# A change to a kernel

A Trainium2 kernel in raw Bass for eight cores. Each change is traced through the code before it is run; then its result is given, and at the end why.

## The inputs

From the reference program:

~~~python
D_MODEL = 1024
BATCH = 1
SEQ = 512
DEPTH = 1
CHUNK = 64
MIX_W = D_MODEL
GLA_HEADS = 4
GLA_DV = MIX_W // 2 // GLA_HEADS
GLA_DK = GLA_DV // 2
GLA_QK_W = GLA_HEADS * GLA_DK
GLA_V_W = GLA_HEADS * GLA_DV
GLA_RANK = 16
GLA_GATE_NORM = 16.0
ATT_HEADS = 8
ATT_DH = (MIX_W - GLA_V_W) // ATT_HEADS
ATT_W = ATT_HEADS * ATT_DH
BAND_CHUNKS = 8
BAND = (BAND_CHUNKS + 1) * CHUNK
REL_CLIP = 128
PEER_HEADS = 8
N_KEYS = 128
N_EXPERTS = N_KEYS * N_KEYS
PEER_DK = 256
PEER_TOPK = 16
PEER_BLOCK = 128
PLE_DIM = 256
RMS_EPS = 1e-6
SPLIT_SIZES = (GLA_QK_W, GLA_QK_W, GLA_V_W, GLA_RANK, GLA_V_W, ATT_W, ATT_W, ATT_W)
SPLIT_POINTS = tuple(int(v) for v in np.cumsum(SPLIT_SIZES)[:-1])
IN_W = sum(SPLIT_SIZES)
kernel_name = 'hybrid_gla_bandattn_peer_ple'
_drawn_inputs = setup_inputs
def setup_inputs(seed: int = 0) -> dict:
    key = jax.random.key(seed)
    ks = jax.random.split(key, 20)
    nrm = jax.random.normal
    D = D_MODEL
    return {
        'x': nrm(ks[0], (BATCH, SEQ, D), jnp.float32),
        'p': nrm(ks[1], (DEPTH, BATCH, SEQ, PLE_DIM), jnp.float32),
        'norm_mix': 1.0 + 0.02 * nrm(ks[2], (DEPTH, D), jnp.float32),
        'w_in': nrm(ks[3], (DEPTH, D, IN_W), jnp.float32) * D ** -0.5,
        'gla_gate_w2': nrm(ks[4], (DEPTH, GLA_RANK, GLA_QK_W), jnp.float32) * GLA_RANK ** -0.5,
        'gla_gate_b': 0.1 * nrm(ks[5], (DEPTH, GLA_QK_W), jnp.float32),
        'gla_head_norm': 1.0 + 0.02 * nrm(ks[6], (DEPTH, GLA_DV), jnp.float32),
        'rel_bias': 0.1 * nrm(ks[7], (DEPTH, ATT_HEADS, 2 * REL_CLIP + 1), jnp.float32),
        'w_out': nrm(ks[8], (DEPTH, MIX_W, D), jnp.float32) * MIX_W ** -0.5,
        'norm_ffn': 1.0 + 0.02 * nrm(ks[9], (DEPTH, D), jnp.float32),
        'peer_wq': nrm(ks[10], (DEPTH, D, PEER_HEADS * PEER_DK), jnp.float32) * D ** -0.5,
        'peer_subkeys': nrm(ks[11], (DEPTH, PEER_HEADS, 2, N_KEYS, PEER_DK // 2), jnp.float32) * (PEER_DK // 2) ** -0.5,
        'peer_u': nrm(ks[12], (DEPTH, N_EXPERTS, D), jnp.float32) * D ** -0.5,
        'peer_v': nrm(ks[13], (DEPTH, N_EXPERTS, D), jnp.float32) * PEER_HEADS ** -0.5,
        'norm_ple': 1.0 + 0.02 * nrm(ks[14], (DEPTH, D), jnp.float32),
        'w_ple_gate': nrm(ks[15], (DEPTH, D, D), jnp.float32) * D ** -0.5,
        'w_ple': nrm(ks[16], (DEPTH, PLE_DIM, D), jnp.float32) * PLE_DIM ** -0.5,
        'final_norm': 1.0 + 0.02 * nrm(ks[17], (D,), jnp.float32),
    }
def setup_inputs(seed=0):
    import zlib
    import numpy as np
    out = dict(_drawn_inputs(seed))
    spreads = {}
    factors = {'gla_head_norm': 3.385,
     'rel_bias': 4.03,
     'norm_ple': 193.778,
     'final_norm': 23.755,
     'norm_ffn': 3.591}
    for name, (base, spread) in spreads.items():
        noise = np.random.default_rng([zlib.crc32(name.encode()), seed]).standard_normal(out[name].shape)
        drawn = base * np.exp(spread * noise) if base else spread * noise
        out[name] = __import__('jax').numpy.asarray(drawn.astype(out[name].dtype))
    for name, factor in factors.items():
        out[name] = (out[name] * factor).astype(out[name].dtype)
    return out
~~~

## The kernel

This version passes the check below. Parts that the changes do not touch are left out, as marked.

~~~python
import numpy as np
import concourse.bass as bass
from concourse import mybir
F32 = mybir.dt.float32
F32R = mybir.dt.float32r
I32 = mybir.dt.int32
U32 = mybir.dt.uint32
ALU = mybir.AluOpType
ACT = mybir.ActivationFunctionType
AX = mybir.AxisListType
P = 128
CORES = 8
SEQ, D = 512, 1024
NT, ND = SEQ // P, D // P
CHUNK = 64
OWN = SEQ - CHUNK
GLA_HEADS, GLA_DK, GLA_DV, RANK = 4, 64, 128, 16
QK_W, V_W = GLA_HEADS * GLA_DK, GLA_HEADS * GLA_DV
NP = GLA_HEADS // 2
ATT_HEADS, ATT_DH = 8, 64
ATT_W = ATT_HEADS * ATT_DH
HP = ATT_HEADS // 2
REL_CLIP = 128
NEAR = REL_CLIP + CHUNK
FAR = SEQ - NEAR
MID = CHUNK // 2
NEG = -1e30
EPS = 1e-6
GATE_NORM = 16.0
PH, NKEYS, TOPK, DK = 8, 128, 16, 128
N_EXPERTS = NKEYS * NKEYS
ROUNDS = PH // 2
PAIRS = ROUNDS * TOPK
PLE = 256
KE = PLE // P
LOWEST = -3.0e38
CAND = [(a, TOPK // (a + 1)) for a in range(TOPK)]
NCAND = sum(n for _, n in CAND)
UC = 256
U_GK, U_GQ, U_AK, U_AQ, U_GV, U_OG, U_AV = 0, 1, (2, 4), (3, 5), 6, 8, 10
U_OUT, U_WQ, U_GATE = 12, 16, 24
N_UNITS = 28
RAW, SPLIT = 4, 3
LAST = N_UNITS - 1
BY_POOL = {3, 7, 9, 11, 13, 15, 17, 18, 19, 20, 21, 23}
LENT, BY_SEQ = 14, range(U_WQ, U_WQ + 2)
BY_PARTS = U_WQ
BY_VALUES, BY_MIXED, BY_KEYS = range(U_WQ + 2, U_WQ + 4), range(U_GATE, U_GATE + 2), range(U_GATE + 2, U_GATE + 3)
G_MIX, G_FFN, G_PLE, G_FINAL = 0, ND, 2 * ND, 3 * ND
FOUND = TOPK // 2
RING, DIAGS, H_ROW = 6, 4, 3
PARTED = 2
PSUM_RING = 6
WARM = 4
class Banks:
    def __init__(self, nc, banks):
        self.banks = banks
        self.full = [nc.alloc_semaphore(f"bank_full{b}") for b in range(len(banks))]
        self.free = [nc.alloc_semaphore(f"bank_free{b}") for b in range(len(banks))]
        self.jobs, self.uses, self.next = {}, [0] * len(banks), 0
    def plan(self, names, ring):
        for name in names:
            b = self.next % ring
            self.jobs[name] = (b, self.uses[b])
            self.uses[b] += 1
            self.next = b + 1
    def all_read(self, b):
        return self.free[b], self.uses[b]
    def at(self, name):
        return self.banks[self.jobs[name][0]]
    def is_free(self, name):
        b, n = self.jobs[name]
        return self.free[b], n
    def is_full(self, name):
        b, n = self.jobs[name]
        return self.full[b], n + 1
    def was_read(self, name):
        b, n = self.jobs[name]
        return self.free[b], n + 1
    def made(self, name):
        return self.full[self.jobs[name][0]], 1
    def read(self, name):
        return self.free[self.jobs[name][0]], 1
class Chain:
    def __init__(self, eng, sem):
        self.eng, self.sem, self.n = eng, sem, 0
    def step(self, ins):
        self.n += 1
        ins.then_inc(self.sem, 1)
    def wait(self, n=None):
        self.eng.wait_ge(self.sem, self.n if n is None else n)
def build(nc, ins, out):
# ... lines 93 to 95 left out
    arena = nc.alloc_sbuf_tensor("arena", [P, (end - base - 64) // 4], F32)
    cursor = [base]
    def room(kib):
        at = cursor[0]
        cursor[0] += int(kib * 1024)
        assert cursor[0] <= end, cursor[0] - end
        return at
    def at(name, shape, offset, dt=F32):
        return nc.alloc_sbuf_tensor_at(name, shape, dt, offset=offset)
    def own(name, shape, dt=F32):
        n = 4
        for s in shape[1:]:
            n *= s
        return at(name, shape, room((n + 31) // 32 * 32 / 1024), dt)
    KB = 1024
    a = room(48)
    XH, XL = at("xg_t_high", [P, ND, SEQ], a, F32R), at("xg_t_low", [P, ND, SEQ], a + 16 * KB, F32R)
    XT, VG, VA = at("x_t", [P, ND, SEQ], a + 32 * KB), \
        at("gla_values", [P, NT, V_W], a + 32 * KB), at("att_values", [P, NT, ATT_W], a + 40 * KB)
    KH = at("att_k_high", [P, HP, SEQ], a + 40 * KB, F32R)
# ... lines 116 to 118 left out
    XR = [at(f"x_rows{t}", [P, D], b + (0, 4, 12, 16)[t] * KB) for t in range(NT)]
    KT, KL, PT = at("att_k_t", [P, HP, SEQ], b), at("att_k_low", [P, HP, SEQ], b, F32R), at("att_p_t", [P, HP, SEQ], b)
    KG, XF = at("gla_k_t", [P, NP, SEQ], b + 8 * KB), at("xf", [P, D], b + 8 * KB)
    OT = at("out_t", [P, ND, CHUNK], b + 8 * KB)
    L, AT = at("log_part", [P, NP, SEQ], b + 12 * KB), at("gla_scores_t", [P, GLA_HEADS, NT * CHUNK], b + 12 * KB)
    hit = at("hit", [P, FOUND, NCAND], b + 12 * KB)
    G = at("log_gates", [P, NP, SEQ], b + 16 * KB)
    HF, HG = at("h_final_t", [P, ND, CHUNK], b + 16 * KB), at("h_final_gained_t", [P, ND, CHUNK], b + 18 * KB)
    c = room(16)
    BIAS, keys_t = at("bias", [P, HP, SEQ], c), at("keys_t", [P, 2 * PH, NKEYS], c)
    S = at("att_scores", [P, HP, SEQ], c + 8 * KB)
    mask = at("valid", [P, SEQ], c + 8 * KB)
    GLR = at("glr_t", [P, SEQ], c + 10 * KB)
# ... lines 132 to 135 left out
    Z = [at(f"ple_gate{j}", [P, 2, CHUNK], c + (8 + j) * KB) for j in range(2)]
    value = at("ple_value_t", [P, ND, CHUNK], c + 12 * KB)
    XI, HS = at("x_own_t", [P, ND, CHUNK], c + 14 * KB), at("h_final_squares_t", [P, ND, CHUNK], c + 14 * KB)
# ... lines 139 to 160 left out
    M2 = own("mixed_split", [P, ND, 2 * CHUNK], F32R)
    HT = at("h_gained_t", [P, ND, CHUNK], cursor[0])
    RD = at("rstd_diag", [P, NT, P], cursor[0])
    MT = own("mixed_t", [P, ND, CHUNK])
    parted_at = cursor[0]
    RB = own("rstd_rows", [P, SEQ])
    QC = own("own_sums", [P, NP, 2, CHUNK])
    QG, Q2 = own("gla_q", [P, NP, CHUNK]), own("gla_q_scaled", [P, NP, 2, CHUNK])
    XO = own("x_own_gained_t", [P, ND, CHUNK])
    XI_IN = at("x_own_t_in", [P, ND, CHUNK], cursor[0])
    QL = at("att_q_low", [P, HP, P], cursor[0], F32R)
    QBD = own("att_q_blocks", [P, HP, P])
    rm_at = cursor[0]
    QH = at("att_q_high", [P, HP, P], rm_at, F32R)
# ... lines 175 to 178 left out
    SG, SQ = own("silu_gate", [P, QK_W]), own("gla_squares", [P, QK_W])
    R2 = [own("halves01", [P, 2 * UC]), at("halves23", [P, 2 * UC], silu_at)]
    R = [R2[j // 2][:, j % 2 * UC:(j % 2 + 1) * UC] for j in range(4)]
# ... lines 182 to 197 left out
    bank = [nc.alloc_psum_tensor(f"bank{j}", [P, SEQ], F32) for j in range(8)]
    acc = bank[PSUM_RING:]
    ps = Banks(nc, bank)
# ... lines 201 to 219 left out
    s_hi, s_gate_hi, s_lo_pool, s_lo_dve = sem("weights_high"), sem("gate_weights_high"), sem("weights_low_pool"), sem("weights_low_dve")
# ... lines 221 to 229 left out
    s_sq, s_mt, s_mh, s_m2 = sem("gla_squared"), sem("gla_out_steps"), sem("mixed_high"), sem("mixed_split_made")
# ... lines 231 to 235 left out
    s_dot, s_gelu, s_diag, s_val = sem("acts_made"), sem("gelu_made"), sem("diag_made"), sem("rows_added")
    s_acc_a, s_acc_d, s_ht = sem("experts_added_act"), sem("experts_added_dve"), sem("h_transposed")
    s_gm, s_hf, s_hs, s_hg = sem("ple_gated"), sem("h_final"), sem("h_final_squared"), \
        sem("h_final_gained")
    s_table, s_final, s_out, s_stored = sem("tables_in"), sem("final_rstd_made"), sem("out_made"), sem("out_stored")
    def low_done(n):
        mine = [k for k in range(n + 1) if (k in BY_POOL) == (n in BY_POOL)]
        return (s_lo_pool if n in BY_POOL else s_lo_dve), len(mine)
    def slot(n):
        for i, n0 in enumerate((LENT, LAST, *BY_SEQ)):
            if n == n0:
                return SPLIT + i
        return (n - 1 if n == LENT + 1 else n) % SPLIT
    places = (*BY_KEYS, *BY_VALUES, *BY_MIXED, LAST, BY_PARTS)
    in_ring = [n for n in range(N_UNITS) if n not in places]
    def raw_slot(n):
        return RAW + places.index(n) if n in places else in_ring.index(n) % RAW
    def raw_parts(n):
        if n == BY_PARTS:
            return [(slice(i * ND // 2, (i + 1) * ND // 2), raw[raw_slot(n)][i][:]) for i in range(2)]
        return [(slice(0, ND), raw[raw_slot(n)][:])]
    def before(n, where):
        return max((k for k in range(n) if where(k) == where(n)), default=None)
    def raw_ready(n):
        return s_raw[raw_slot(n)], 16 * len(raw_parts(n)) * sum(raw_slot(k) == raw_slot(n) for k in range(n + 1))
# ... lines 261 to 266 left out
    def buffer(k):
        o = parts.index("wo0")
        return k - o if o <= k < o + 6 else k % 2
    def was_folded(k):
        o = parts.index("wo0")
        return (s_hmade, (k - o) // 2 + 1) if o <= k < o + 4 else ps.is_full(folds[k])
    tok = [slice(t * P, (t + 1) * P) for t in range(NT)]
    with nc.Block() as block:
# ... lines 275 to 296 left out
            def x_t(d):
                sp.dma_start(XT[:, d, :], ins["x_t"][:, d * SEQ:(d + 1) * SEQ]).then_inc(s_xt[d], 16)
            def first(i):
                sp.dma_start(raw[0][:, 2 * i:2 * i + 2, :].rearrange("p k n -> p (k n)"),
                             ins["weights"][0, :, 2 * i * UC:2 * (i + 1) * UC]).then_inc(s_raw[0] if i == 3 else s_raw0[i], 16)
# ... lines 302 to 347 left out
        def _(pool):
            nc.gpsimd.memset(ident[:], 0.0).then_inc(s_const, 1)
            pool.wait_ge(s_const, 1)
            nc.gpsimd.affine_select(out=ident[:], in_=ident[:], compare_op=ALU.not_equal, fill=1.0, base=0,
                                    pattern=[[-1, P]], channel_multiplier=1).then_inc(s_const, 1)
            pool.wait_ge(s_const, 2)
            nc.gpsimd.affine_select(out=dup[:], in_=ident[:], compare_op=ALU.not_equal, fill=1.0, base=CHUNK,
                                    pattern=[[-1, P]], channel_multiplier=1).then_inc(s_const, 1)
            pool.wait_ge(s_const, 3)
            nc.gpsimd.affine_select(out=dup[:], in_=dup[:], compare_op=ALU.not_equal, fill=1.0, base=-CHUNK,
                                    pattern=[[-1, P]], channel_multiplier=1).then_inc(s_const, 1)
            nc.gpsimd.memset(causal_f[:], 1.0).then_inc(s_const, 1)
            pool.wait_ge(s_const, 5)
            nc.gpsimd.affine_select(out=causal_f[:], in_=causal_f[:], compare_op=ALU.is_ge, fill=0.0, base=CHUNK,
                                    pattern=[[1, CHUNK]], channel_multiplier=-1).then_inc(s_const, 1)
            nc.gpsimd.memset(QBD[:], 0.0).then_inc(s_const, 1)
            nc.gpsimd.iota(iota[:], [[1, NCAND]], base=0, channel_multiplier=0,
                           allow_small_or_imprecise_dtypes=True).then_inc(s_iota, 1)
            def low(n):
                pool.wait_ge(s_hi, n + 1)
                s = slot(n)
                nc.gpsimd.tensor_tensor(wl[s][:], raw[raw_slot(n)][:], wh[s][:].bitcast(F32), ALU.subtract)\
                    .then_inc(s_lo_pool, 1)
            pool.wait_ge(s_gain, 16)
            for d in range(ND):
                pool.wait_ge(s_xt[d], 16)
                nc.gpsimd.tensor_scalar(XO[:, d, :], XT[:, d, OWN:SEQ], gain_t[:, G_FFN + d:G_FFN + d + 1], None, ALU.mult)\
                    .then_inc(s_xo, 1)
            low(3)
            pool.wait_ge(s_bias, 48)
            for h in range(HP):
                nc.gpsimd.tensor_scalar(BIAS[:, h, 0:FAR], mask[:, 0:FAR], bias_far[:, h:h + 1], None, ALU.add)\
                    .then_inc(s_biased, 1)
                nc.gpsimd.tensor_tensor(BIAS[:, h, FAR:SEQ], BIAS[:, h, FAR:SEQ], mask[:, FAR:SEQ], ALU.add)\
                    .then_inc(s_biased, 1)
            for n in sorted(BY_POOL):
                if U_AK[1] < n < U_WQ + 2:
                    low(n)
            pool.wait_ge(s_xi, 16)
            pool.wait_ge(*ps.is_full("wo2"))
            nc.gpsimd.tensor_copy(XI[:], XI_IN[:]).then_inc(s_xi_moved, 1)
            low(U_WQ + 2)
            for j in range(PAIRS):
                if j == 0:
                    pool.wait_ge(*ps.is_full(("wq", 0, 1)))
                if j < 3 or j % FOUND == 0:
                    pool.wait_ge(s_idx, j + 1 if j < 2 else j // FOUND * FOUND + FOUND)
                if j == H_ROW:
                    pool.wait_ge(s_h0_used, 1)
                    for g in range(2):
                        pool.wait_ge(*ps.was_read(f"gain{g}"))
                if RING - len(BY_VALUES) <= j < RING:
                    pool.wait_ge(*low_done(BY_VALUES[j - RING]))
                elif j >= RING:
                    pool.wait_ge(s_val, j - RING + 1)
                if j < PAIRS - PARTED:
                    nc.gpsimd.indirect_dma_start(row[j % RING][:], None, ins["uv"], bass.IndirectOffsetOnAxis(
                        ap=expert[:, j:j + 1], axis=0)).then_inc(s_row[j % RING], 16)
                for n, after in ((U_WQ + 3, RING - 3), (U_WQ + 4, RING - 1), (U_WQ + 5, TOPK - 4), (U_WQ + 7, 2 * TOPK - 4)):
                    if j == after:
                        low(n)
            pool.wait_ge(s_last_idx, 2)
            for part in range(2):
                for k in range(PARTED):
                    j = PAIRS - PARTED + k
                    nc.gpsimd.indirect_dma_start(
                        row[j % RING][:, part * D:(part + 1) * D], None, ins["uv"].rearrange("e (h d) -> (e h) d", h=2),
                        bass.IndirectOffsetOnAxis(ap=last_parts[:, part * PARTED + k:part * PARTED + k + 1], axis=0))\
                        .then_inc(s_row[j % RING] if part else s_last_u[k], 16)
            for d in range(ND):
                if d % 2 == 0:
                    pool.wait_ge(s_hf, d // 2 + 1)
                nc.gpsimd.tensor_scalar(HG[:, d, :], HF[:, d, :], gain_t[:, G_FINAL + d:G_FINAL + d + 1], None, ALU.mult)\
                    .then_inc(s_hg, 1)
        @block.tensor
        def _(pe):
            mm = nc.tensor.matmul
            def columns(name, n, half):
                pe.wait_ge(*low_done(n))
                pe.wait_ge(*ps.is_free(name))
                o, s, col = ps.at(name)[:], slot(n), slice(half * P, (half + 1) * P)
                for d in range(ND):
                    mm(o, wh[s][:, d, col], XH[:, d, :], start=(d == 0), stop=False)
                    mm(o, wh[s][:, d, col], XL[:, d, :], start=False, stop=False)
                    last = mm(o, wl[s][:, d, col], XH[:, d, :], start=False, stop=(d == ND - 1))
                last.then_inc(*ps.made(name))
            def rows(name, n, t):
                pe.wait_ge(*low_done(n))
                pe.wait_ge(*ps.is_free(name))
                o, s = ps.at(name)[:, 0:UC], slot(n)
                for d in range(ND):
                    mm(o, XH[:, d, tok[t]], wh[s][:, d, :], start=(d == 0), stop=False)
                    mm(o, XH[:, d, tok[t]], wl[s][:, d, :], start=False, stop=False)
                    last = mm(o, XL[:, d, tok[t]], wh[s][:, d, :], start=False, stop=(d == ND - 1))
                last.then_inc(*ps.made(name))
            def halves(name, n, split, first=0, end=ND):
                if first == 0:
                    pe.wait_ge(*low_done(n))
                    pe.wait_ge(*ps.is_free(name))
                o, s = ps.at(name)[:, 0:UC], slot(n)
                for d in range(first, end):
                    mm(o, split[:, d, :], wh[s][:, d, :], start=(d == 0), stop=False)
                    last = mm(o, split[:, d, :], wl[s][:, d, :], start=False, stop=(d == ND - 1))
                if end == ND:
                    last.then_inc(*ps.made(name))
            def fold_t(name, k, part0=0, free=True):
                pe.wait_ge(*ps.was_read(parts[k]))
                if free:
                    pe.wait_ge(*ps.is_free(name))
                for i in range(2):
                    last = mm(ps.at(name)[:, (part0 + i) * CHUNK:(part0 + i + 1) * CHUNK], R[buffer(k)][:, i * P:(i + 1) * P],
                              dup[:, 0:CHUNK], start=True, stop=True)
                return last
# ... lines 461 to 560 left out
            for t in range(NT):
                rows(("av", 1, t), U_AV + 1, t)
            pe.wait_ge(*ps.is_free("pv"))
            for h in range(HP):
                if h % 2 == 0:
                    for t in range(NT):
                        pe.wait_ge(*ps.was_read(("av", h // 2, t)))
                pe.wait_ge(*ps.was_read(("p_t", h)))
                for t in range(NT):
                    last = mm(ps.at("pv")[:, h * P:(h + 1) * P], VA[:, t, h * P:(h + 1) * P], PT[:, h, tok[t]],
                              start=(t == 0), stop=(t == NT - 1))
            last.then_inc(*ps.made("pv"))
            def add_t(k):
                fold_t(f"wo{k}_t", 5 + k).then_inc(*ps.made(f"wo{k}_t"))
            pe.wait_ge(s_m2, 1)
            halves("wo0", U_OUT, M2, 0, GLA_HEADS)
            halves("wo1", U_OUT + 1, M2, 0, GLA_HEADS)
            halves("wo2", U_OUT + 2, M2, 0, GLA_HEADS // 2)
            pe.wait_ge(s_m2, 2)
            halves("wo0", U_OUT, M2, GLA_HEADS)
            halves("wo1", U_OUT + 1, M2, GLA_HEADS)
            add_t(0)
            halves("wo2", U_OUT + 2, M2, GLA_HEADS // 2)
            add_t(1)
            halves("wo3", U_OUT + 3, M2, 0, ND // 2)
            add_t(2)
# ... lines 587 to 598 left out
            def query_t(r):
                for half in range(2):
                    name = ("q_t", r, half)
                    fold_t(name, 9 + 2 * r + half).then_inc(*ps.made(name))
            def key_scores(r):
                pe.wait_ge(*ps.is_free(("sc", r)))
                for half in range(2):
                    pe.wait_ge(*ps.was_read(("q_t", r, half)))
                    for side in range(2):
                        last = mm(ps.at(("sc", r))[half * CHUNK:(half + 1) * CHUNK, side * NKEYS:(side + 1) * NKEYS],
                                  QT[:, 2 * half + side, :], keys_t[:, 2 * (half * ROUNDS + r) + side, :],
                                  start=True, stop=True)
                last.then_inc(*ps.made(("sc", r)))
            def embed():
                pe.wait_ge(*ps.is_free("value"))
                for d in range(ND):
                    for k in range(KE):
                        last = mm(ps.at("value")[:, d * CHUNK:(d + 1) * CHUNK], w_emb[k][:, d * P:(d + 1) * P], p_t[:, k, :],
                                  start=(k == 0), stop=(k == KE - 1))
                last.then_inc(*ps.made("value"))
            def query(r, half):
                halves(("wq", r, half), U_WQ + 2 * r + half, X2)
# ... lines 621 to 671 left out
            def squares(k):
                if k == 0:
                    pe.wait_ge(*ps.is_free("final"))
                pe.wait_ge(s_hs, k + 1)
                for d in (2 * k, 2 * k + 1):
                    last = mm(ps.at("final")[:, 0:CHUNK], ones[:, 0:P], HS[:, d, :], start=(d == 0), stop=(d == ND - 1))
                if k == 3:
                    last.then_inc(*ps.made("final"))
            def fold_gate(k):
                fold_t(f"g{k}_t", 17 + k).then_inc(*ps.made(f"g{k}_t"))
# ... lines 682 to 698 left out
        def _(act):
            A = nc.scalar.activation
            def high(n, part=None):
                act.wait_ge(*raw_ready(n))
                if n in BY_SEQ:
                    act.wait_ge(*ps.is_full(("av", 1, NT - 1)))
                elif n == LENT:
                    act.wait_ge(*ps.is_full("gla_o"))
                elif n >= SPLIT:
                    act.wait_ge(*ps.is_full(unit_last[before(n, slot)]))
                for d, came in raw_parts(n):
                    if part is not None:
                        d = slice(part * ND // 2, (part + 1) * ND // 2)
                        came = came[:, d, :]
                    made = A(wh[slot(n)][:, d, :], came, ACT.Copy)
                if part != 0:
                    made.then_inc(s_hi, 1)
            def high_gate(n, half):
                if half == 0:
                    act.wait_ge(*raw_ready(n))
                    if n == LAST:
                        for k in range(2):
                            act.wait_ge(*low_done(U_WQ + 5 + k))
                    else:
                        act.wait_ge(*ps.is_full(unit_last[before(n, slot)]))
                for d in range(half * ND // 2, (half + 1) * ND // 2):
                    last = A(wh[slot(n)][:, d, :], raw[raw_slot(n)][:, d, :], ACT.Copy,
                             scale=gain_t[:, G_PLE + d:G_PLE + d + 1])
                last.then_inc(s_gate_hi, 1)
            def halves(name, **factor):
                k = parts.index(name)
                act.wait_ge(*ps.is_full(name))
                if before(k, buffer) is not None:
                    act.wait_ge(*was_folded(before(k, buffer)))
                A(R[buffer(k)][:], ps.at(name)[:, 0:UC], ACT.Copy, **factor).then_inc(*ps.read(name))
            def x_high(d):
                act.wait_ge(s_xt[d], 16)
                A(XH[:, d, :], XT[:, d, :], ACT.Copy, scale=gain_t[:, G_MIX + d:G_MIX + d + 1]).then_inc(s_xh, 1)
# ... lines 737 to 781 left out
            def value_rows(v, half, t):
                name, to = (v, half, t), VG if v == "gv" else VA
                act.wait_ge(*ps.is_full(name))
                A(to[:, t, half * UC:(half + 1) * UC], ps.at(name)[:, 0:UC], ACT.Copy, scale=rstd[:, t:t + 1]).then_inc(*ps.read(name))
# ... lines 786 to 807 left out
            A(SQ[:], ps.at("gla_o")[:, 0:UC], ACT.Square).then_inc(s_sq, 1)
            act.wait_ge(*ps.was_read("og_t"))
            A(SG[:], SG[:], ACT.Silu).then_inc(s_sg, 1)
            value_rows("av", 0, 0)
            act.wait_ge(*ps.is_full("gla_ssq"))
            A(RM[:], ps.at("gla_ssq")[:, 0:UC], ACT.Sqrt, scale=1.0 / GLA_DV, bias=eps[:]).then_inc(*ps.read("gla_ssq"))
            value_rows("av", 0, 2)
            high(13)
            high(LENT)
            act.wait_ge(s_mt, 2)
            A(M2[:, 0:GLA_HEADS, 0:CHUNK], MT[:, 0:GLA_HEADS, :], ACT.Copy).then_inc(s_mh, 1)
            for t in range(0, NT, 2):
                value_rows("av", 1, t)
            high(15)
            high(BY_SEQ[0])
            act.wait_ge(*ps.was_read("pv"))
            A(M2[:, GLA_HEADS:ND, 0:CHUNK], MT[:, GLA_HEADS:ND, :], ACT.Copy).then_inc(s_mh, 1)
            high(BY_SEQ[1])
            def own_norm(k, h, junk):
                A(junk, h[:], ACT.Square, accum_out=ssq[:, k:k + 1]).then_inc(s_ssq, 1)
                act.wait_ge(s_ssq, k + 1)
                A(rms[:, k:k + 1], ssq[:, k:k + 1], ACT.Sqrt, scale=1.0 / D, bias=eps[:]).then_inc(s_rms, 1)
            def own_high(k):
                if k == 0:
                    act.wait_ge(*low_done(BY_PARTS))
                act.wait_ge(*ps.was_read(f"wo{k}_t"))
                A(X2[:, 2 * k:2 * k + 2, 0:CHUNK], HT[:, 2 * k:2 * k + 2, :], ACT.Copy).then_inc(s_x2h, 1)
            def query_t(r, half):
                act.wait_ge(*ps.is_full(("q_t", r, half)))
                if r:
                    act.wait_ge(*ps.is_full(("sc", r - 1)))
                A(QT[:, 2 * half:2 * half + 2, :], ps.at(("q_t", r, half))[:, 0:P].rearrange("p (s t) -> p s t", s=2),
                  ACT.Copy).then_inc(*ps.read(("q_t", r, half)))
            halves("wo0")
            halves("wo1")
# ... lines 843 to 860 left out
            def gate_exp(r):
                act.wait_ge(s_best, r + 1)
                A(gate[:, r * TOPK:(r + 1) * TOPK], best[:, r, :], ACT.Exp, scale=rstd[:, NT:NT + 1], bias=nbest[:, r:r + 1],
                  accum_out=gsum[:, r:r + 1]).then_inc(s_gexp, 1)
# ... lines 865 to 898 left out
            def sigmoid(k):
                act.wait_ge(*ps.is_full(f"g{k}_t"))
                if k >= 2:
                    act.wait_ge(s_hf, k - 1)
                A(Z[k % 2][:].rearrange("p d t -> p (d t)"), ps.at(f"g{k}_t")[:, 0:P], ACT.Sigmoid)\
                    .then_inc(*ps.read(f"g{k}_t"))
            act.wait_ge(s_rstd, NT + 2)
            for k in range(4):
# ... lines 907 to 913 left out
            act.wait_ge(*ps.is_full("final"))
            A(final[:], ps.at("final")[:, 0:CHUNK], ACT.Sqrt, scale=1.0 / D, bias=eps[:]).then_inc(*ps.read("final"))
        @block.vector
        def _(dve):
            V_ = nc.vector
            def low(n):
                dve.wait_ge(s_hi, n + 1)
                if n == LENT:
                    dve.wait_ge(*ps.is_full(("p_t", HP - 1)))
                for d, came in raw_parts(n):
                    last = V_.tensor_tensor(wl[slot(n)][:, d, :], came, wh[slot(n)][:, d, :].bitcast(F32), ALU.subtract)
                last.then_inc(s_lo_dve, 1)
            def low_gate(n, half):
                dve.wait_ge(s_gate_hi, 2 * (n - U_GATE) + half + 1)
                for d in range(half * ND // 2, (half + 1) * ND // 2):
                    last = V_.scalar_tensor_tensor(out=wl[slot(n)][:, d, :], in0=raw[raw_slot(n)][:, d, :],
                                                   scalar=gain_t[:, G_PLE + d:G_PLE + d + 1],
                                                   in1=wh[slot(n)][:, d, :].bitcast(F32), op0=ALU.mult, op1=ALU.subtract)
                if half:
                    last.then_inc(s_lo_dve, 1)
            def invert(k):
                dve.wait_ge(s_rms, k + 1)
                V_.reciprocal(rstd[:, k:k + 1], rms[:, k:k + 1]).then_inc(s_rstd, 1)
                dve.wait_ge(s_rstd, k + 1)
            V_.memset(ones[:], 1.0).then_inc(s_dconst, 1)
            V_.memset(eps[:], EPS).then_inc(s_dconst, 1)
            def x_low(d):
                dve.wait_ge(s_xh, d + 1)
                V_.scalar_tensor_tensor(out=XL[:, d, :], in0=XT[:, d, :], scalar=gain_t[:, G_MIX + d:G_MIX + d + 1],
                                        in1=XH[:, d, :].bitcast(F32), op0=ALU.mult, op1=ALU.subtract).then_inc(s_xl, 1)
            for i in range(4):
                d = slice(2 * i, 2 * i + 2)
                dve.wait_ge(*((s_hi, 1) if i == 3 else (s_hi0, i + 1)))
                V_.tensor_tensor(wl[0][:, d, :], raw[0][:, d, :], wh[0][:, d, :].bitcast(F32), ALU.subtract)\
                    .then_inc(s_lo_dve if i == 3 else s_lo0, 1)
# ... lines 949 to 965 left out
            def scaled(dst, name, rows=P):
                dve.wait_ge(*ps.is_full(name))
                V_.tensor_tensor(dst, ps.at(name)[0:rows, :], RB[0:rows, :], ALU.mult).then_inc(*ps.read(name))
# ... lines 969 to 1033 left out
            def value_rows(v, half, t):
                name, to = (v, half, t), VG if v == "gv" else VA
                dve.wait_ge(*ps.is_full(name))
                V_.tensor_scalar(to[:, t, half * UC:(half + 1) * UC], ps.at(name)[:, 0:UC], rstd[:, t:t + 1], None, ALU.mult)\
                    .then_inc(*ps.read(name))
# ... lines 1039 to 1045 left out
            for par in range(2):
# ... lines 1047 to 1051 left out
                V_.copy_predicated(AT[:, par::2, past:past + CHUNK], causal[:].unsqueeze(1).broadcast_to([P, NP, CHUNK]),
                                   s[:, :, past:past + CHUNK]).then_inc(*ps.read(name))
            dve.wait_ge(s_biased, 2 * HP)
            for h in range(HP):
                name = ("score", h)
                dve.wait_ge(*ps.is_full(name))
                V_.scalar_tensor_tensor(out=S[:, h, :], in0=ps.at(name)[:], scalar=ATT_DH ** -0.5, in1=BIAS[:, h, :],
                                        op0=ALU.mult, op1=ALU.add).then_inc(*ps.read(name))
                dve.wait_ge(*ps.was_read(name))
                V_.tensor_reduce(nmax[:, h:h + 1], S[:, h, :], AX.X, ALU.max, negate=True).then_inc(s_mx, 1)
            for h in range(HP):
                dve.wait_ge(s_p, h + 1)
                V_.reciprocal(rinv[:, h:h + 1], rsum[:, h:h + 1]).then_inc(s_ri, 1)
                dve.wait_ge(s_ri, h + 1)
                V_.tensor_scalar(S[:, h, :], S[:, h, :], rinv[:, h:h + 1], None, ALU.mult).then_inc(s_pn, 1)
            for t in range(1, NT, 2):
                value_rows("gv", 1, t)
            low(10)
            low(12)
            dve.wait_ge(*ps.is_full("og_t"))
            V_.tensor_tensor(SG[:].rearrange("p (h t) -> p h t", h=GLA_HEADS),
                             ps.at("og_t")[:, 0:UC].rearrange("p (h t) -> p h t", h=GLA_HEADS),
                             RB[:, OWN:SEQ].unsqueeze(1).broadcast_to([P, GLA_HEADS, CHUNK]), ALU.mult)\
                .then_inc(*ps.read("og_t"))
            value_rows("av", 0, 1)
            dve.wait_ge(*ps.was_read("gla_ssq"))
            V_.reciprocal(RM[:], RM[:]).then_inc(s_mt, 1)
            dve.wait_ge(s_mt, 1)
            mixed = MT[:, 0:GLA_HEADS, :].rearrange("p h t -> p (h t)")
            V_.tensor_tensor(mixed, ps.at("gla_o")[:, 0:UC], RM[:], ALU.mult).then_inc(*ps.read("gla_o"))
            dve.wait_ge(*ps.was_read("gla_o"))
            dve.wait_ge(s_sg, 1)
            V_.scalar_tensor_tensor(out=mixed, in0=mixed, scalar=head_norm[:], in1=SG[:], op0=ALU.mult,
                                    op1=ALU.mult).then_inc(s_mt, 1)
            def mixed_low(k, a, b):
                dve.wait_ge(s_mh, k + 1)
                V_.tensor_tensor(M2[:, a:b, CHUNK:2 * CHUNK], MT[:, a:b, :], M2[:, a:b, 0:CHUNK].bitcast(F32),
                                 ALU.subtract).then_inc(s_m2, 1)
            value_rows("av", 0, 3)
            low(LENT)
            for h in range(HP):
                name = ("p_t", h)
                dve.wait_ge(*ps.is_full(name))
                V_.tensor_copy(PT[:, h, :], ps.at(name)[:]).then_inc(*ps.read(name))
            mixed_low(0, 0, GLA_HEADS)
            for t in range(1, NT, 2):
                value_rows("av", 1, t)
            dve.wait_ge(*ps.is_full("pv"))
            o = ps.at("pv")[:].rearrange("p (h t) -> p h t", h=HP)
            V_.tensor_copy(MT[0:ATT_DH, GLA_HEADS:ND, :], o[0:ATT_DH, :, 0:CHUNK])
            V_.tensor_copy(MT[ATT_DH:P, GLA_HEADS:ND, :], o[ATT_DH:P, :, CHUNK:P]).then_inc(*ps.read("pv"))
            mixed_low(1, GLA_HEADS, ND)
            low(U_WQ)
            def add_t(k):
                name = f"wo{k}_t"
                dve.wait_ge(*ps.is_full(name))
                for d in (2 * k, 2 * k + 1):
                    o = ps.at(name)[:, (d % 2) * CHUNK:(d % 2 + 1) * CHUNK]
                    last = V_.scalar_tensor_tensor(out=HT[:, d, :], in0=o, scalar=gain_t[:, G_FFN + d:G_FFN + d + 1],
                                                   in1=XO[:, d, :], op0=ALU.mult, op1=ALU.add)
                last.then_inc(*ps.read(name))
            def own_low(k):
                dve.wait_ge(s_x2h, k + 1)
                V_.tensor_tensor(X2[:, 2 * k:2 * k + 2, CHUNK:2 * CHUNK], HT[:, 2 * k:2 * k + 2, :],
                                 X2[:, 2 * k:2 * k + 2, 0:CHUNK].bitcast(F32), ALU.subtract).then_inc(s_x2l, 1)
            dve.wait_ge(s_xo, ND)
            for k in range(4):
                add_t(k)
                own_low(k)
            runs, off = [], 0
            for x, n in CAND:
                if runs and runs[-1][2] == n:
                    runs[-1][1] += 1
                else:
                    runs.append([x, 1, n, off])
                off += n
            ch = Chain(dve, s_sel)
            def pairs(dst, first, scale, second):
                for x, nx, n, o in runs:
                    ch.step(V_.scalar_tensor_tensor(
                        out=dst[:, o:o + nx * n].rearrange("p (a b) -> p a b", b=n),
                        in0=first[:, x:x + nx].unsqueeze(2).broadcast_to([P, nx, n]), scalar=scale,
                        in1=second[:, 0:n].unsqueeze(1).broadcast_to([P, nx, n]), op0=ALU.mult, op1=ALU.add))
            def best_keys(r):
# ... lines 1136 to 1140 left out
                V_.max_index(idx[:, 0, 0:8], top[:, 0, 0:8], sc[0])
                V_.max_index(idx[:, 1, 0:8], top[:, 1, 0:8], sc[1]).then_inc(*ps.read(("sc", r)))
                ch.step(V_.match_replace(rest[:, 0, :], top[:, 0, 0:8], sc[0], LOWEST))
                dve.wait_ge(*ps.was_read(("sc", r)))
                if r == 0:
                    ch.step(V_.scalar_tensor_tensor(out=exf[:, 0:1], in0=idx[:, 0, 0:1], scalar=float(NKEYS),
# ... lines 1147 to 1154 left out
            def candidates(r):
                ch.wait()
                pairs(cv, top[:, 0, :], 1.0, top[:, 1, :])
                values = ch.n
                ch.step(V_.max_index(idx[:, 0, 8:16], top[:, 0, 8:16], rest[:, 0, :]))
                ch.wait(values)
                ch.step(V_.max(best[:, r, 0:8], cv[:]))
                chosen = ch.n
                ch.step(V_.max_index(idx[:, 1, 8:16], top[:, 1, 8:16], rest[:, 1, :]))
                ch.wait(chosen)
                ch.step(V_.max_index(pos[:, 0:8], best[:, r, 0:8], cv[:]))
                placed = ch.n
                ch.wait(placed - 1)
                pairs(ce, idx[:, 0, :], float(NKEYS), idx[:, 1, :])
                ch.wait(placed)
            def second_best(r):
                ch.step(V_.match_replace(cr[:], best[:, r, 0:8], cv[:], LOWEST))
                ch.wait()
                ch.step(V_.max(best[:, r, 8:16], cr[:]))
                ch.wait()
                V_.tensor_scalar(nbest[:, r:r + 1], best[:, r, 0:1], rstd[:, NT:NT + 1], -1.0, ALU.mult, ALU.mult)\
                    .then_inc(s_best, 1)
                ch.step(V_.max_index(pos[:, 8:16], best[:, r, 8:16], cr[:]))
                ch.wait()
            def found(r, first, end):
                mine = slice(first, end)
                ch.step(V_.tensor_copy(posf[:, mine], pos[:, mine]))
                ch.wait()
                if r == 0:
                    dve.wait_ge(s_iota, 1)
                for j in range(first, end):
                    ch.step(V_.scalar_tensor_tensor(out=hit[:, j % FOUND, :], in0=iota[:], scalar=posf[:, j:j + 1], in1=ce[:],
                                                    op0=ALU.is_equal, op1=ALU.mult, accum_out=exf[:, j:j + 1]))
                ch.wait()
                V_.tensor_copy(expert[:, r * TOPK + first:r * TOPK + end], exf[:, mine]).then_inc(s_idx, end - first)
            def gates(r):
                dve.wait_ge(s_gexp, r + 1)
                V_.reciprocal(ginv[:, r:r + 1], gsum[:, r:r + 1]).then_inc(s_gate, 1)
                dve.wait_ge(s_gate, 2 * r + 1)
                g = gate[:, r * TOPK:(r + 1) * TOPK]
                V_.tensor_scalar(g, g, ginv[:, r:r + 1], None, ALU.mult).then_inc(s_gate, 1)
                dve.wait_ge(s_gate, 2 * r + 2)
            def weigh(j):
                if j == 0:
                    for g in range(2):
                        dve.wait_ge(*ps.was_read(f"gain{g}"))
                u = row[j % RING][:, 0:D]
                dve.wait_ge(*((s_row[j % RING], 16 * (j // RING + 1)) if j < PAIRS - PARTED
                              else (s_last_u[j - PAIRS + PARTED], 16)))
                V_.scalar_tensor_tensor(out=u, in0=u, scalar=1.0, in1=XF[:], op0=ALU.mult, op1=ALU.mult,
# ... lines 1205 to 1208 left out
                V_.tensor_scalar(diag[j % DIAGS][:], dup[:], gel[:, j:j + 1], gate[:, j:j + 1], ALU.mult, ALU.mult)\
                    .then_inc(s_diag, 1)
            best_keys(0)
            candidates(0)
            found(0, 1, 2)
            found(0, 2, FOUND)
            invert(NT)
            for g in range(2):
                mine = slice(g * SEQ, (g + 1) * SEQ)
                dve.wait_ge(*ps.is_full(f"gain{g}"))
                V_.scalar_tensor_tensor(out=XF[:, mine], in0=H0[:, mine], scalar=rstd[:, NT:NT + 1],
                                        in1=ps.at(f"gain{g}")[:], op0=ALU.mult, op1=ALU.mult).then_inc(*ps.read(f"gain{g}"))
            second_best(0)
            found(0, FOUND, TOPK)
            gates(0)
            for r in range(ROUNDS):
                for i in range(TOPK):
# ... lines 1226 to 1238 left out
                                for part in range(2):
                                    V_.tensor_scalar(last_parts[:, part * PARTED:(part + 1) * PARTED],
                                                     exf[:, TOPK - PARTED:TOPK], 2.0, float(part), ALU.mult, ALU.add)\
                                        .then_inc(s_last_idx, 1)
                        elif i == 12:
                            gates(r + 1)
                    if r == 0 and i == 14:
                        low(U_WQ + 6)
                    for n, where in ((U_GATE, (2, 2)), (U_GATE + 1, (3, 2)), (U_GATE + 2, (3, 5)), (LAST, (3, 8))):
                        for half in range(2):
                            if where == (r, i - half):
                                low_gate(n, half)
            dve.wait_ge(s_val, PAIRS + 1)
            V_.tensor_copy(H[:, SEQ:D], acc[1][:]).then_inc(s_acc_d, 1)
            for g in range(2):
                dve.wait_ge(s_x2h, 4 + g + 1)
                V_.tensor_tensor(X2[:, 4 * g:4 * g + 4, CHUNK:2 * CHUNK], acc[g][:, 0:UC].rearrange("p (d t) -> p d t", d=4),
                                 X2[:, 4 * g:4 * g + 4, 0:CHUNK].bitcast(F32), ALU.subtract).then_inc(s_x2l, 1)
            invert(NT + 1)
            dve.wait_ge(*ps.was_read("value"))
            for k in range(4):
                mine = slice(2 * k, 2 * k + 2)
                dve.wait_ge(*ps.was_read(f"g{k}_t"))
                V_.tensor_tensor(Z[k % 2][:], Z[k % 2][:], value[:, mine, :], ALU.mult).then_inc(s_gm, 1)
                dve.wait_ge(s_gm, k + 1)
                V_.tensor_tensor(HF[:, mine, :], Z[k % 2][:], acc[k // 2][:, k % 2 * P:(k % 2 + 1) * P]
                                 .rearrange("p (d t) -> p d t", d=2), ALU.add).then_inc(s_hf, 1)
                dve.wait_ge(s_hf, k + 1)
                V_.tensor_tensor(HS[:, mine, :], HF[:, mine, :], HF[:, mine, :], ALU.mult).then_inc(s_hs, 1)
            dve.wait_ge(*ps.was_read("final"))
            V_.reciprocal(final[:], final[:]).then_inc(s_final, 1)
            dve.wait_ge(s_final, 1)
# ... lines 1271 to 1275 left out
_SHAPES = {
# ... lines 1277 to 1281 left out
def kernel(x, p, norm_mix, w_in, gla_gate_w2, gla_gate_b, gla_head_norm, rel_bias, w_out, norm_ffn, peer_wq, peer_subkeys,
# ... lines 1283 to 1286 left out
    ins = {n: nc.dram_tensor(n, s, F32, kind="ExternalInput").ap() for n, s in _SHAPES.items()}
    out = nc.dram_tensor("out_t", (P, ND * CHUNK), F32, kind="ExternalOutput").ap()
    build(nc, ins, out)
    def rows(w):
        w = np.asarray(w)
        return w.reshape(-1, P, w.shape[1]).transpose(1, 0, 2)
# ... lines 1293 to 1300 left out
    where = np.minimum(2 * REL_CLIP, 2 * REL_CLIP + np.arange(CHUNK)[:, None] - np.arange(NEAR)[None, :])
    def by_pair(b):
        return np.ascontiguousarray(b.reshape(HP, 2, CHUNK, -1).transpose(1, 2, 0, 3).reshape(P, HP, -1))
# ... lines 1304 to 1326 left out
        mine = np.concatenate([np.zeros((pad, D), seq.dtype), seq[:seen]])
# ... lines 1328 to 1338 left out
~~~

## The check

Each version is built for the chip and then run in the instruction-level simulator with its race detector on. The run must end, and the outputs must be finite and agree with the reference within bounds. A version can fail by a data race, a semaphore race, a deadlock, NaN or inf, wrong values, a read of memory that it has not written, or a refusal by the build. The simulator fills memory that was never written with NaN and refuses most reads of bytes that still belong to an earlier tile. The race detector takes semaphore waits and drains, with what follows from them, as order. Queue order serves between TensorE's matmuls and transposes, except in the row-tile case below; on another engine it does not order a compute instruction's write after an earlier compute instruction's read, whatever the distance. It also counts as data races, when nothing orders them, two engines on one PSUM bank and 32-partition quadrant, reads included; two matmuls from different row tiles of one tiling mode into one bank and quadrant; and two Pool instructions in which different Q7 cores both read or both write the same 16 partitions, the cores being counted from each operand's start partition. A wait on an engine's compute instruction covers its earlier compute instructions. Most reads of SBUF or PSUM bytes last written under another tensor's name are refused, padding included.

## Change 1, to the kernel above

~~~diff
--- before.py
+++ after.py
@@ -42,7 +42,8 @@
 N_UNITS = 28
 RAW, SPLIT = 4, 3
 LAST = N_UNITS - 1
-BY_POOL = {3, 7, 9, 11, 13, 15, 17, 18, 19, 20, 21, 23}
+BY_POOL = (3, 7, 9)
+MADE = (*range(15), 16, 15, *range(17, N_UNITS))
 LENT, BY_SEQ = 14, range(U_WQ, U_WQ + 2)
 BY_PARTS = U_WQ
 BY_VALUES, BY_MIXED, BY_KEYS = range(U_WQ + 2, U_WQ + 4), range(U_GATE, U_GATE + 2), range(U_GATE + 2, U_GATE + 3)
@@ -239,8 +240,10 @@
         sem("h_final_gained")
     s_table, s_final, s_out, s_stored = sem("tables_in"), sem("final_rstd_made"), sem("out_made"), sem("out_stored")
     def low_done(n):
-        mine = [k for k in range(n + 1) if (k in BY_POOL) == (n in BY_POOL)]
+        mine = [k for k in MADE[:MADE.index(n) + 1] if (k in BY_POOL) == (n in BY_POOL)]
         return (s_lo_pool if n in BY_POOL else s_lo_dve), len(mine)
+    def high_done(n):
+        return s_hi, MADE.index(n) + 1
     def slot(n):
         for i, n0 in enumerate((LENT, LAST, *BY_SEQ)):
             if n == n0:
@@ -364,7 +367,7 @@
             nc.gpsimd.iota(iota[:], [[1, NCAND]], base=0, channel_multiplier=0,
                            allow_small_or_imprecise_dtypes=True).then_inc(s_iota, 1)
             def low(n):
-                pool.wait_ge(s_hi, n + 1)
+                pool.wait_ge(*high_done(n))
                 s = slot(n)
                 nc.gpsimd.tensor_tensor(wl[s][:], raw[raw_slot(n)][:], wh[s][:].bitcast(F32), ALU.subtract)\
                     .then_inc(s_lo_pool, 1)
@@ -380,13 +383,11 @@
                     .then_inc(s_biased, 1)
                 nc.gpsimd.tensor_tensor(BIAS[:, h, FAR:SEQ], BIAS[:, h, FAR:SEQ], mask[:, FAR:SEQ], ALU.add)\
                     .then_inc(s_biased, 1)
-            for n in sorted(BY_POOL):
-                if U_AK[1] < n < U_WQ + 2:
-                    low(n)
+            low(7)
+            low(9)
             pool.wait_ge(s_xi, 16)
             pool.wait_ge(*ps.is_full("wo2"))
             nc.gpsimd.tensor_copy(XI[:], XI_IN[:]).then_inc(s_xi_moved, 1)
-            low(U_WQ + 2)
             for j in range(PAIRS):
                 if j == 0:
                     pool.wait_ge(*ps.is_full(("wq", 0, 1)))
@@ -403,9 +404,6 @@
                 if j < PAIRS - PARTED:
                     nc.gpsimd.indirect_dma_start(row[j % RING][:], None, ins["uv"], bass.IndirectOffsetOnAxis(
                         ap=expert[:, j:j + 1], axis=0)).then_inc(s_row[j % RING], 16)
-                for n, after in ((U_WQ + 3, RING - 3), (U_WQ + 4, RING - 1), (U_WQ + 5, TOPK - 4), (U_WQ + 7, 2 * TOPK - 4)):
-                    if j == after:
-                        low(n)
             pool.wait_ge(s_last_idx, 2)
             for part in range(2):
                 for k in range(PARTED):
@@ -576,7 +574,7 @@
             halves("wo0", U_OUT, M2, 0, GLA_HEADS)
             halves("wo1", U_OUT + 1, M2, 0, GLA_HEADS)
             halves("wo2", U_OUT + 2, M2, 0, GLA_HEADS // 2)
-            pe.wait_ge(s_m2, 2)
+            pe.wait_ge(s_m2, 3)
             halves("wo0", U_OUT, M2, GLA_HEADS)
             halves("wo1", U_OUT + 1, M2, GLA_HEADS)
             add_t(0)
@@ -818,10 +816,14 @@
             A(M2[:, 0:GLA_HEADS, 0:CHUNK], MT[:, 0:GLA_HEADS, :], ACT.Copy).then_inc(s_mh, 1)
             for t in range(0, NT, 2):
                 value_rows("av", 1, t)
+            high(BY_SEQ[0])
             high(15)
-            high(BY_SEQ[0])
-            act.wait_ge(*ps.was_read("pv"))
-            A(M2[:, GLA_HEADS:ND, 0:CHUNK], MT[:, GLA_HEADS:ND, :], ACT.Copy).then_inc(s_mh, 1)
+            act.wait_ge(*ps.is_full("pv"))
+            for par in range(2):
+                mine = slice(par * ATT_DH, (par + 1) * ATT_DH)
+                A(M2[mine, GLA_HEADS:ND, 0:CHUNK],
+                  ps.at("pv")[mine, :].rearrange("p (h t) -> p h t", h=HP)[:, :, par * CHUNK:(par + 1) * CHUNK], ACT.Copy)\
+                    .then_inc(s_mh, 1)
             high(BY_SEQ[1])
             def own_norm(k, h, junk):
                 A(junk, h[:], ACT.Square, accum_out=ssq[:, k:k + 1]).then_inc(s_ssq, 1)
@@ -917,7 +919,7 @@
         def _(dve):
             V_ = nc.vector
             def low(n):
-                dve.wait_ge(s_hi, n + 1)
+                dve.wait_ge(*high_done(n))
                 if n == LENT:
                     dve.wait_ge(*ps.is_full(("p_t", HP - 1)))
                 for d, came in raw_parts(n):
@@ -1067,6 +1069,7 @@
             for t in range(1, NT, 2):
                 value_rows("gv", 1, t)
             low(10)
+            low(11)
             low(12)
             dve.wait_ge(*ps.is_full("og_t"))
             V_.tensor_tensor(SG[:].rearrange("p (h t) -> p h t", h=GLA_HEADS),
@@ -1083,25 +1086,28 @@
             dve.wait_ge(s_sg, 1)
             V_.scalar_tensor_tensor(out=mixed, in0=mixed, scalar=head_norm[:], in1=SG[:], op0=ALU.mult,
                                     op1=ALU.mult).then_inc(s_mt, 1)
-            def mixed_low(k, a, b):
-                dve.wait_ge(s_mh, k + 1)
-                V_.tensor_tensor(M2[:, a:b, CHUNK:2 * CHUNK], MT[:, a:b, :], M2[:, a:b, 0:CHUNK].bitcast(F32),
-                                 ALU.subtract).then_inc(s_m2, 1)
             value_rows("av", 0, 3)
+            low(13)
             low(LENT)
             for h in range(HP):
                 name = ("p_t", h)
                 dve.wait_ge(*ps.is_full(name))
                 V_.tensor_copy(PT[:, h, :], ps.at(name)[:]).then_inc(*ps.read(name))
-            mixed_low(0, 0, GLA_HEADS)
+            dve.wait_ge(s_mh, 1)
+            V_.tensor_tensor(M2[:, 0:GLA_HEADS, CHUNK:2 * CHUNK], MT[:, 0:GLA_HEADS, :], M2[:, 0:GLA_HEADS, 0:CHUNK].bitcast(F32),
+                             ALU.subtract).then_inc(s_m2, 1)
             for t in range(1, NT, 2):
                 value_rows("av", 1, t)
-            dve.wait_ge(*ps.is_full("pv"))
-            o = ps.at("pv")[:].rearrange("p (h t) -> p h t", h=HP)
-            V_.tensor_copy(MT[0:ATT_DH, GLA_HEADS:ND, :], o[0:ATT_DH, :, 0:CHUNK])
-            V_.tensor_copy(MT[ATT_DH:P, GLA_HEADS:ND, :], o[ATT_DH:P, :, CHUNK:P]).then_inc(*ps.read("pv"))
-            mixed_low(1, GLA_HEADS, ND)
-            low(U_WQ)
+            low(BY_SEQ[0])
+            for par in range(2):
+                mine = slice(par * ATT_DH, (par + 1) * ATT_DH)
+                dve.wait_ge(s_mh, 2 + par)
+                last = V_.tensor_tensor(M2[mine, GLA_HEADS:ND, CHUNK:2 * CHUNK],
+                                        ps.at("pv")[mine, :].rearrange("p (h t) -> p h t", h=HP)
+                                        [:, :, par * CHUNK:(par + 1) * CHUNK],
+                                        M2[mine, GLA_HEADS:ND, 0:CHUNK].bitcast(F32), ALU.subtract)
+                last.then_inc(s_m2, 1)
+            low(15)
             def add_t(k):
                 name = f"wo{k}_t"
                 dve.wait_ge(*ps.is_full(name))
@@ -1118,6 +1124,9 @@
             for k in range(4):
                 add_t(k)
                 own_low(k)
+                if k == 1:
+                    low(BY_SEQ[1])
+            low(U_WQ + 2)
             runs, off = [], 0
             for x, n in CAND:
                 if runs and runs[-1][2] == n:
@@ -1212,6 +1221,7 @@
             candidates(0)
             found(0, 1, 2)
             found(0, 2, FOUND)
+            low(U_WQ + 3)
             invert(NT)
             for g in range(2):
                 mine = slice(g * SEQ, (g + 1) * SEQ)
@@ -1242,8 +1252,9 @@
                                         .then_inc(s_last_idx, 1)
                         elif i == 12:
                             gates(r + 1)
-                    if r == 0 and i == 14:
-                        low(U_WQ + 6)
+                    for n, where in ((U_WQ + 4, (0, 4)), (U_WQ + 5, (0, 7)), (U_WQ + 6, (0, 14)), (U_WQ + 7, (1, 14))):
+                        if where == (r, i):
+                            low(n)
                     for n, where in ((U_GATE, (2, 2)), (U_GATE + 1, (3, 2)), (U_GATE + 2, (3, 5)), (LAST, (3, 8))):
                         for half in range(2):
                             if where == (r, i - half):
~~~

### Trace

1. The diff, hunk by hunk:
- `BY_POOL` becomes (3, 7, 9), and a new tuple `MADE` swaps units 15 and 16.
- `low_done` counts along `MADE`. The new `high_done` gives `s_hi` targets.
- Pool `low` waits on `high_done`.
- The Pool loop over `sorted(BY_POOL)` becomes `low(7)` and `low(9)`. Pool's `low(U_WQ + 2)` and its four lows inside the row loop go.
- PE waits for `s_m2` at 3 instead of 2.
- ACT makes unit 16 before 15. It also reads bank "pv" itself, in two partition halves, into M2 (two `s_mh` increments).
- DVE `low` waits on `high_done`. `low(11)`, `low(13)`, `low(15)`, `low(17)`, `low(18)` and `low(19)` arrive, with 20, 21 and 23 at places in the round loop.
- DVE `mixed_low` is replaced. The copies pv to MT go, and the second M2 low half is formed from "pv" in two halves (two `s_m2` increments).

2. Do the counts of `MADE` agree with the DVE's issue order? `MADE` is 0..14, 16, 15, 17..27. Without 3, 7 and 9 the DVE order is 0, 1, 2, 4, 5, 6, 8, 10, 11, 12, 13, 14, 16, 15, 17, 18, and so on. The printed DVE calls run 10, 11, 12, 13, `LENT`=14, `BY_SEQ[0]`=16, 15, `BY_SEQ[1]`=17 (after k == 1), 18, 19, then 20 at (0,4), 21 at (0,7), 22 at (0,14), 23 at (1,14), then gates 24 to 27. `low_done(16)` gives 13 and `low_done(15)` gives 14, so both counts match. Pool targets for 3, 7 and 9 are 1, 2 and 3. The DVE calls below 10 sit in left-out lines and those units were not in the old `BY_POOL`, so they keep their maker. This closes.

3. Does `s_hi` follow the same order? ACT runs `high(13)`, `high(LENT)`, `high(BY_SEQ[0])`, `high(15)`, `high(BY_SEQ[1])`. `high_done(16)` is index 15 + 1 = 16 and `high_done(15)` is 17. Unit 17 is at index 17, target 18. The printed order agrees. The ACT calls for 18 and later are left out.

4. Can `high(16)` before `high(15)` block? `high(16)` waits for `is_full(("av", 1, NT - 1))`. PE makes that row set from unit 11 and needs `low_done(11)`: DVE `low(11)` now comes before the "og_t" wait. Its own wait is `high_done(11)` = 12. ACT's `high(11)` is in a left-out part. Unit 15 is in slot (15 - 1) % 3 = 2, and the unit before it there is 11, the same PE work. Both waits are met by the same PE jobs, whose banks drain through `value_rows` on DVE (odd t) and ACT (even t), all before these calls. No cycle shows.

5. Do ACT and DVE touch bank "pv" together? ACT par 0 reads partitions 0-63 after `act.wait_ge(*ps.is_full("pv"))`, then par 1 reads 64-127. DVE par 0 waits `s_mh` ≥ 2; `s_mh` is 1 after the first GLA half, 2 after par 0 and 3 after par 1. So DVE on 0-63 can overlap ACT on 64-127, which is other quadrants. DVE par 1 waits for 3. The Trainium skill's PSUM page lets different quadrants of one bank be accessed together. PE wrote "pv" before the full increment, and `is_full` reaches DVE through ACT's wait. Nothing conflicts here.

6. Are the shapes and operands right? `ps.at("pv")[mine, :]` is 64 partitions × 512, rearranged to 4 × 128 and cut to 64 columns, giving [64, 4, 64]. `M2[mine, 4:8, 0:64]` is [64, 4, 64]. In `tensor_tensor` one input is PSUM and the other SBUF, so only one comes from PSUM, and both start at partition 0 or both at 64. The values equal the old diagonal blocks: columns 0-63 for rows 0-63, columns 64-127 for rows 64-127. Legal and equal.

7. Does PE still wait long enough for M2? `s_m2`: 1 after the GLA low half, 2 after par 0, 3 after par 1. The first `pe.wait_ge(s_m2, 1)` is unchanged, the second now asks for 3, and each increment follows a wait on the ACT half. Total increments are 3. MT's upper half is no longer written. Its printed readers were `mixed_low(1, ...)` and the ACT copy, both removed. This closes too.

8. What went with the removed blocks? The removed DVE line was `V_.tensor_copy(MT[ATT_DH:P, GLA_HEADS:ND, :], o[ATT_DH:P, :, CHUNK:P]).then_inc(*ps.read("pv"))`. The removed waits are `ps.was_read("pv")` on ACT and `ps.is_full("pv")` on DVE. Is the increment `ps.read("pv")` placed anywhere else now? The ACT halves end in `.then_inc(s_mh, 1)`. The DVE halves end in `last.then_inc(s_m2, 1)`. No added line holds `ps.read("pv")`. The left-out lines are unchanged, and there the passing code had its one release already in the removed line; a second would have broken the count.

9. What does the missing release do? Let "pv" be use n of bank b: `self.jobs["pv"] = (b, n)`, and `plan` raises `uses[b]` to n + 1. The next job on b is (b, n + 1), and its `is_free` waits `free[b]` ≥ n + 1. Every earlier reader has given one increment each, so `free[b]` stands at n. Only the release of "pv" could bring n + 1. The next job's own read comes after its own write, which sits behind this wait. So the wait is never met.

10. Does a later job on that bank exist and wait? The plan calls are left out, so b cannot be stated. In the six-bank ring, `self.next = b + 1` spreads the jobs that follow (wo0..wo3 and their `_t` folds, wq and q_t for four rounds, sc) over every bank several times. `halves` with first 0 and the printed `fold_t` calls wait on `is_free`; `key_scores` does as well. If b were 6 or 7, the banks become `acc`, and `all_read(b)` returns `uses[b]`, which also includes "pv". Its caller is not printed, but that helper would meet the same shortfall. With the ring, PE stops at the first such job, and ACT and DVE stop behind it in `halves` and `add_t`.

11. Remaining places, briefly. Pool's `low_done(BY_VALUES[j - RING])` at j = 4 and 5 needs units 18 and 19. DVE issues both before it needs row 4, so no cycle shows. DVE `low(17)` between folds needs `high(17)`, issued by ACT before `halves("wo0")`. The row ring reuse of raw bytes keeps its waits.

12. Could a race come first? The dropped waits guard MT's upper half, which is no longer written, and the bank, which DVE now reads behind ACT's wait for `is_full` and which is held too long rather than too short. Nothing printed is unordered. The certain fault is the absent free increment for "pv". The forecast is that PE waits for ever at the next job in the bank of "pv", and the run deadlocks.

Verdict before the run: it deadlocks (chance of passing: 4 in 100).

### Result

The version deadlocked.

~~~text
DeadlockException: Deadlock detected!
simulate(): machine quiescent with 43 timeline(s) still parked — deadlock:
  core 0 I-1640: parked on SemWait { wait: SyncWait { sync_type: semaphore, id: 115, ant_name: Some("bank_free7"), wait_mode: sem_ge_imm, wait_value: Some(6), wait_reg: None }, receive_overhead_ns: 29 }
  core 0 I-2414: parked on SemWait { wait: SyncWait { sync_type: semaphore, id: 144, ant_name: Some("h_made"), wait_mode: sem_ge_imm, wait_value: Some(1), wait_reg: None }, receive_overhead_ns: 8 }
[cut]
~~~

## Trying a fix

Steps 8 and 9 found it. The first printed wait is `bank_free7` at 6, which fits "pv" as use 5 of bank 7, its `ps.read("pv")` lost. The `h_made` line is a second parked timeline, and the rest is cut. The release must follow all four reads.

~~~diff
--- before.py
+++ after.py
@@ -575,5 +575,6 @@
             halves("wo1", U_OUT + 1, M2, 0, GLA_HEADS)
             halves("wo2", U_OUT + 2, M2, 0, GLA_HEADS // 2)
-            pe.wait_ge(s_m2, 3)
+            pe.wait_ge(s_m2, 2)
+            pe.wait_ge(*ps.was_read("pv"))
             halves("wo0", U_OUT, M2, GLA_HEADS)
             halves("wo1", U_OUT + 1, M2, GLA_HEADS)
@@ -1107,5 +1108,5 @@
                                         [:, :, par * CHUNK:(par + 1) * CHUNK],
                                         M2[mine, GLA_HEADS:ND, 0:CHUNK].bitcast(F32), ALU.subtract)
-                last.then_inc(s_m2, 1)
+                last.then_inc(*(ps.read("pv") if par else (s_m2, 1)))
             low(15)
             def add_t(k):
~~~

The DVE's second half follows its first half and, through `s_mh` at 3, both ACT reads, so its increment frees the bank at the right time. It also shows M2 complete, so PE waits for it beside `s_m2` at 2, and each instruction keeps one increment. Later work has not run yet: the moved `low` calls could still wait on left-out ACT calls in a circle, which is the main risk. Chance of passing: 85 in 100.

The patched version passed the check.

The run confirms the missing release and shows that the forecast's circle of `low` calls did not arise; the patched version was not run on a chip. The patch cures the fault and gives up no part of the change. Its `pe.wait_ge(s_m2, 2)` is redundant, since the wait for "pv" covers the DVE's earlier half, but adds no order. Placing "pv" in bank 7 guesses at left-out plan calls. No printed place shows the same slip.

## Why change 1 failed

The rule comes from the code: `plan` counts one use per job, and `is_free` or `all_read` waits until every earlier use has been released by one `ps.read`. Before the change the DVE's second copy out of "pv" gave that release, and ACT's wait for it kept M2's upper half behind both copies. A chip would be harmed: the guide to hangs lists an unsatisfiable semaphore wait as a cause. No chip run was made.

The trace in hindsight. The forecast was right. Step 8 decided it by finding no `ps.read("pv")` on any added line, and step 9 gave the arithmetic. Step 10 says "ACT and DVE stop behind it in `halves` and `add_t`". The message does not settle the ACT half: ACT's `halves` holds the `was_folded` wait, but the parked line may be a left-out one. The `add_t` half is not borne out: in the printed code `h_made` at 1 is first asked for by parts 11 and 12, after wo0 to wo3 (parts 5 to 8) and the first two wq parts, 9 and 10. If ACT is parked there, `add_t` was likely already finished. The same step's "six-bank ring" covers banks 0 to 5 only. The message names bank 7, so if "pv" lies there, that ring is not what stopped the run, and the alternative that step 10 gives, an `acc` bank, is the one that applies. Whether the parked wait comes from `all_read` or `is_free` is not shown. The patched version's pass settles that the missing release was what stopped the run.

To carry over. When a change replaces the instruction that released a counted PSUM bank, check that the use still gets exactly one release, ordered after every new read of the bank, and that waits which relied on the old increments are recounted.
